# A change to a kernel

A Trainium2 kernel in raw Bass. Each change is traced through the code before it is run; then its result is given, and at the end why.

## The inputs

From the reference program:

~~~python
D_MODEL = 1024
BATCH = 1
SEQ = 512
DEPTH = 1
N_MIXERS = 2
N_META = 16
FOX_HEADS = 16
FOX_HEAD_DIM = D_MODEL // FOX_HEADS
FOX_Q_BLOCK = 128
HGRN_EXPAND = 128
HGRN_HEADS = D_MODEL // HGRN_EXPAND
HGRN_DK = HGRN_EXPAND
HGRN_DV = D_MODEL // HGRN_HEADS
HGRN_CHUNK = 64
FFN_HIDDEN = -(-8 * D_MODEL // (3 * 256)) * 256
N_FOX = (DEPTH + N_MIXERS - 1) // N_MIXERS
N_HGRN = DEPTH // N_MIXERS
EPS = 1e-6
CHUNK = 64
D_CONV = D_MODEL
CONV_K = 31
SSM_EXPAND = 2
D_INNER = SSM_EXPAND * D_MODEL
SSM_HEADDIM = 64
SSM_HEADS = D_INNER // SSM_HEADDIM
SSM_GROUPS = 4
SSM_HPG = SSM_HEADS // SSM_GROUPS
SSM_STATE = 128
SSM_CONV_K = 4
N_BRANCHES = 2
IN_GLU = 2 * D_CONV
IN_Z = D_INNER
IN_XBC = D_INNER + 2 * SSM_GROUPS * SSM_STATE
IN_DT = SSM_HEADS
IN_GATE = N_BRANCHES * D_MODEL
D_IN_PROJ = IN_GLU + IN_Z + IN_XBC + IN_DT + IN_GATE
MOE_GROUPS = 8
MOE_EXPERTS_PER_GROUP = 8
N_EXPERTS = MOE_GROUPS * MOE_EXPERTS_PER_GROUP
MOE_TOP_K = 2
D_FF_EXPERT = D_MODEL // 2
def setup_inputs(seed=0):
    out = dict(first_inputs(seed))
    for name, value in second_inputs(seed + 1).items():
        if name != "x":
            out[name + "_2"] = value
    return out
def setup_inputs(seed=0):
    import zlib
    import numpy as np
    out = dict(_drawn_inputs(seed))
    spreads = {}
    factors = {'attn_norm': 6.557,
     'ffn_norm': 3.544,
     'fox_q_norm': 8.0,
     'fox_k_norm': 8.0,
     'b_ada_2': 2.958,
     'norm1_g_2': 7.913,
     'cv_dw_b_2': 8.0,
     'cv_ln_g_2': 8.0,
     'cv_ln_b_2': 8.0,
     'ssm_conv_b_2': 8.0,
     'd_skip_2': 168.803,
     'ssm_norm_g_2': 8.0,
     'norm2_g_2': 6.317,
     'b_grp_2': 8.0,
     'b_er_2': 8.0,
     'final_g_2': 23.86}
    for name, (base, spread) in spreads.items():
        noise = np.random.default_rng([zlib.crc32(name.encode()), seed]).standard_normal(out[name].shape)
        drawn = base * np.exp(spread * noise) if base else spread * noise
        out[name] = jnp.asarray(drawn.astype(out[name].dtype))
    for name, factor in factors.items():
        out[name] = (out[name] * factor).astype(out[name].dtype)
    return out
~~~

## The kernel

This version passes the check below. Parts that the changes do not touch are left out, as marked.

~~~python
from collections import namedtuple
from contextlib import ExitStack
import numpy as np
import concourse.bass as bass
from concourse import mybir
F32 = mybir.dt.float32
U32 = mybir.dt.uint32
I32 = mybir.dt.int32
F32R = mybir.dt.float32r
ALU = mybir.AluOpType
ACT = mybir.ActivationFunctionType
AX = mybir.AxisListType.X
T = 512
NM = 16
# ... lines 15 to 25 left out
PARAM_COLS = [("attn_norm", 8), ("ffn_norm", 8), ("final_norm", 8), ("qg", 1), ("kg", 1), ("bf", 1), ("norm1", 8),
# ... lines 27 to 36 left out
PO, PN = offsets(PARAM_COLS)
NG = 6
# ... lines 39 to 57 left out
        self.ps, self.full, self.free = ps, full, free
# ... lines 59 to 73 left out
    def wait_ge(self, sem, value):
        if self.seen.get(id(sem), 0) < value:
            self.seen[id(sem)] = value
            self.engine.wait_ge(sem, value)
class Count:
    def __init__(self, sem):
        self.sem, self.n = sem, 0
    def next(self):
        self.n += 1
        return self.sem
# ... lines 84 to 101 left out
def bank_table(ps):
# ... lines 103 to 106 left out
    def norm(stage, j, skip=()):
# ... lines 108 to 118 left out
        for nt in range(4 * c, 4 * c + 4):
# ... lines 120 to 127 left out
    for c in range(2):
# ... lines 129 to 131 left out
        held = {ps("v", c, tt).bank for tt in range(4)}
        for kk in range(4):
            norm("v", 4 * c + kk, held)
        t("vs", c)
        ada(2 + c)
    for nt in range(8):
# ... lines 138 to 141 left out
    for nt in range(8):
# ... lines 143 to 147 left out
    ps.before = list(ps.count)
# ... lines 149 to 154 left out
    ps.turn = 0
    for nt in range(8):
        t("op", nt)
        if nt in (3, 5):
# ... lines 159 to 162 left out
        for nt in range(k0, k0 + nk):
# ... lines 164 to 167 left out
        for nt in range(8):
# ... lines 169 to 174 left out
    for q in range(4):
        for what, nt in conv_tiles(q):
            t(what, nt, skip=taps)
        if q == 0:
            t("dt", skip=taps)
        if q == 1:
            t("dtt", skip=taps)
    t("red", skip=taps)
    held = taps | {ps("red").bank}
    for tt in range(4):
        t("bt", tt, skip=held)
    t("eg", 0, skip=held)
    t("eg", 1, skip=held)
    t("acc", skip=held)
    for nt in range(2, NG):
        t("eg", nt, skip=held)
    t("xbc", 8)
    t("xbc", 9)
    t("ln")
    t("xbc", 10, skip={ps("ln").bank})
    t("lnb")
    held = {ps("xbc", 8 + j).bank for j in range(3)} | {ps("lnb").bank}
    t("xbc", 11, skip=held)
    held = {ps("xbc", 8 + j).bank for j in range(4)}
    t("sb", skip=held)
    for nt in range(8):
        t("co", nt, skip=held)
        if nt == 1:
# ... lines 203 to 213 stand in the diff
        t("yo", p)
        t("yd", p)
        t(*(("xbc", n) if g < 3 else ("eg", NG)))
        if g > 0:
# ... lines 218 to 222 left out
        t(*(("xbc", n + 1) if g < 3 else ("eg", NG + 1)))
# ... lines 224 to 226 left out
        if g < 3:
            t("xbc", n + 2)
            t("xbc", n + 3)
# ... lines 230 to 234 left out
    for nt in range(8):
        t("so", nt, skip={ps("rx").bank})
    for nt in range(8):
# ... lines 238 to 245 left out
    for tt in range(4):
        if tt == 2:
            t("pos")
        for half in range(2):
            t("tok", tt, half, "h2", skip={ps("pos").bank} if tt > 1 else ())
# ... lines 251 to 265 left out
def weight_table(a, RG, RR, wf, wdt, sem):
# ... lines 267 to 282 left out
    def rows(w, c0):
        ap = load((0, (8, 512), wrows(w, 0, 8, c0, 512))).rearrange("p (k n) -> p k n", k=8)
        for j in range(4):
            grans.append((len(loads) - 1, ap[:, 2 * j:2 * j + 2, :]))
# ... lines 287 to 291 left out
    def held(make, *args):
# ... lines 293 to 298 left out
    def tiles(*cols):
        ap = load(*[(1024 * i, (8, 128), wrows(a["w_in"], 0, 8, c, 128)) for i, c in enumerate(cols)])
        for i in range(len(cols)):
            grans.append((len(loads) - 1, ap[:, 1024 * i:1024 * (i + 1)].rearrange("p (k n) -> p k n", k=8)))
# ... lines 303 to 327 left out
        for nt in range(k0, k0 + n, 2):
# ... lines 329 to 350 left out
            by_tile.update(zip([("xbc", 8 + 4 * g + j) for j in range(4)], held(block, a["w_in"], 4096 + 512 * g)))
# ... lines 352 to 368 left out
    def whole(*key):
        u = ps(*key)
        out.append((u.full, u.n + 1))
# ... lines 372 to 374 left out
    for nt in range(8):
# ... lines 376 to 382 left out
        for nt in range(8):
            whole(what, nt)
    for half, (k0, nk) in enumerate(HALVES):
        for nt in range(k0, k0 + nk):
            whole("hg", nt)
            whole("hu", nt)
        for nt in range(8):
# ... lines 390 to 396 left out
    for nt in range(NG):
        whole("eg", nt)
    for nt in range(8, 12):
        whole("xbc", nt)
    for nt in range(8):
# ... lines 402 to 409 left out
    for nt in range(8):
        whole("mo", nt)
    return out
def build_program(nc, a):
    with ExitStack() as ctx:
        sem = {n: ctx.enter_context(nc.semaphore(n)) for n in DMA_SEMS + SEMS}
        osem = {n: ctx.enter_context(nc.semaphore("o_" + n)) for n in LOOP_SEMS}
        full = [ctx.enter_context(nc.semaphore(f"full{b}")) for b in range(8)]
        free = [ctx.enter_context(nc.semaphore(f"free{b}")) for b in range(8)]
        parts = {}
        for name, off, n in [(f"r{off}", off, n) for off, n in PARTS_AT] + [("ring_r", 32768 + 2 * WC, 2 * WC)]:
            with ExitStack() as under:
                if off:
                    under.enter_context(nc.sbuf_tensor("before_" + name, [128, off], F32))
                parts[name] = under.enter_context(nc.sbuf_tensor(name, [128, n], F32R))
        A = ctx.enter_context(nc.sbuf_tensor("arena", [128, 32768], F32))
        RG = ctx.enter_context(nc.sbuf_tensor("ring", [128, 4 * WC], F32))
        CS = ctx.enter_context(nc.sbuf_tensor("consts_sb", [128, CN], F32))
        PR = ctx.enter_context(nc.sbuf_tensor("params_sb", [128, PN], F32))
        SCR = ctx.enter_context(nc.sbuf_tensor("scr", [128, 1640], F32))
        CBM = ctx.enter_context(nc.sbuf_tensor("cbm", [128, 512], F32))
        ST = ctx.enter_context(nc.sbuf_tensor("stat", [128, 16], F32))
        PS = ctx.enter_context(nc.psum_tensor("ps", [128, 8, 512], F32))
        RR = parts["ring_r"]
        PSF = PS[:, :, :].rearrange("p a b -> p (a b)")
        ps = Banks(PS, full, free)
# ... lines 436 to 442 left out
        def pc(name, k):
            at, _ = PO[name]
            return PR[:, at + k:at + k + 1]
# ... lines 446 to 454 left out
        ident, ones, bones = C("ident"), C("ones"), C("bones")
# ... lines 456 to 462 left out
        ACC = [RST, CBM[:, 0:512]]
# ... lines 464 to 486 left out
        UW = T + 30
        u_rows, cv = view(8192, 8, UW), view(12528, 8, T)
        cvH, cvL = parts_at(8192, 8), parts_at(12528, 8)
        ymix = view(28672, 8, T)
        Bf, Cf, Bt = view(18432, 4, T), view(20480, 4, T), view(22528, 4, 512)
        RAW = [A[:, at:at + 515] for at in (24576, 25092, 16640)] + [SCR[:, 0:515]]
# ... lines 493 to 497 left out
        xsf, xdt, yT = view(8192, 4, T), view(10240, 4, 512), view(28672, 8, T)
# ... lines 499 to 554 left out
        for name, nk in [("x", 8), ("fn", 8), ("fin", 8), ("ln", 8)] + [(("gn", g), 4) for g in range(4)] + [("n2", 8)]:
# ... lines 556 to 560 left out
        diags = {name: i + 2 for i, name in enumerate(["x", "fn", "fin", "ln", ("gn", 0), ("gn", 1), ("gn", 2), ("gn", 3), "rx", "n2"])}
        on_dve = {"x": (0, 1, 3, 5, 7), "fn": (1, 3, 5, 7), "n1": tuple(range(8)), "ln": (1, 3, 5, 7), "y": tuple(range(1, 16, 2))}
        lows, n_lows = {}, {"lo_p": 0, "lo_d": 0}
        for name, nk in (("x", 8), ("fn", 8), ("n1", 8), ("ln", 8), ("y", 16)):
            for k in range(nk):
                which = "lo_d" if k in on_dve[name] else "lo_p"
                n_lows[which] += 1
                lows[name, k] = sem[which], n_lows[which]
# ... lines 569 to 600 left out
            return ap, s, before9[i % 9] + 16 * (i // 9 + 1)
        XN = Split(hnH, hnL, lambda k: lows["x", k])
        XO = Split(oH, oL, lambda k: (sem["o_lo"], k + 1))
        XF = Split(fH, fL, lambda k: lows["fn", k])
        XH = [Split(hidH, hidL, lambda k, k0=k0: (sem["hid_lo"], k0 + k + 1)) for k0, _ in HALVES]
# ... lines 606 to 611 stand in the diff
        def pe(e):
            w = Once(e)
            t_next = [0]
            def granule():
                t = t_next[0]
# ... lines 617 to 619 left out
            def tile(out, X, use, k0=0, first=True, last=True, between={}):
# ... lines 621 to 624 left out
                for k in range(nk):
                    if k in between:
                        between[k]()
                    w.wait_ge(*X.ready(k0 + k))
                    e.matmul(out, wh[:, k, :], X.hi[:, k0 + k, :], start=first and k == 0, stop=False)
                    e.matmul(out, wh[:, k, :], X.lo[:, k0 + k, :], start=False, stop=False)
                    m = e.matmul(out, wl[:, k, :], X.hi[:, k0 + k, :], start=False, stop=last and k == nk - 1)
# ... lines 632 to 635 left out
            def pair(uses, X, k0=0, first=True, last=True):
# ... lines 637 to 641 left out
                for k in range(nk):
                    w.wait_ge(*X.ready(k0 + k))
                    for use, (_, wh, wl) in zip(uses, gs):
                        e.matmul(use.ap, wh[:, k, :], X.hi[:, k0 + k, :], start=first and k == 0, stop=False)
                        e.matmul(use.ap, wh[:, k, :], X.lo[:, k0 + k, :], start=False, stop=False)
                        m = e.matmul(use.ap, wl[:, k, :], X.hi[:, k0 + k, :], start=False, stop=last and k == nk - 1)
                        if k == nk - 1:
                            m.then_inc(use.full if last else sem["gr_used"], 1)
            def filler(out, n):
                for _ in range(n):
                    e.matmul(out, ones[:, 0:64], CS[:, 0:256], start=True, stop=True)
# ... lines 653 to 656 left out
            def whole(*key, X, m=128, between={}):
                use = ps(*key)
                tile(use.ap[0:m], X, use, between=between)
            def sums_by_token(name, off=0):
# ... lines 661 to 667 left out
                for tt in range(4):
                    at = slice(off + 128 * tt, off + 128 * tt + 128)
                    for x in both[0]:
                        m = e.matmul(u.ap[:, tt:tt + 1], x[:, at], ones[:, 0:1], start=x is both[0][0], stop=x is both[0][1])
                    if many == 2:
# ... lines 673 to 675 left out
                        for x in both[1]:
                            m = e.matmul(out, x[:, at], ones[:, 0:1], start=False, stop=x is both[1][1])
                m.then_inc(u.full, 1)
                if name == "x":
                    u = ps("xq")
                    w.wait_ge(u.free, u.n)
                    for x in both[0]:
                        m = e.matmul(u.ap[0:NM, 0:1], x[:, 0:NM], ones[:, 0:1], start=x is both[0][0], stop=x is both[0][1])
                    m.then_inc(u.full, 1)
            def spread(name, *key):
# ... lines 686 to 688 left out
                e.matmul(u.ap, ones, RST[:, :T], start=True, stop=True).then_inc(u.full, 1)
# ... lines 690 to 712 left out
            def head_norm(stage, j):
                i = norm_at(stage, j)[0]
                if i is not None:
                    w.wait_ge(sem["nsq"], i + 1)
                    for seg, (s0, n) in enumerate(SEGL if i < 8 else SEGT):
                        u = ps("nm", i, seg)
                        w.wait_ge(u.free, u.n)
                        e.matmul(u.ap[:, :n], bones, TMP[i % 2][:, s0:s0 + n], start=True, stop=True).then_inc(u.full, 1)
# ... lines 721 to 725 left out
            e.matmul(u.ap[:, 0:NM], ones[0:NM, :], RST[0:NM, T:L], start=True, stop=True).then_inc(u.full, 1)
# ... lines 727 to 783 left out
            def scores(m):
                i, qt = divmod(m, 4)
                ln = NM + 128 * (qt + 1)
# ... lines 787 to 865 left out
            def conv_sum(k):
                u = ps("red")
                w.wait_ge(sem["cv"], k + 1)
# ... lines 869 to 895 left out
            whole("eg", 0, X=X1)
            whole("eg", 1, X=X1)
            conv_sum(4)
            conv_sum(5)
            u = ps("acc")
# ... lines 901 to 905 left out
            for nt in range(2, NG):
                whole("eg", nt, X=X1)
            conv_sum(6)
            conv_sum(7)
            whole("xbc", 8, X=X1)
            whole("xbc", 9, X=X1)
            sums_by_token("ln")
            whole("xbc", 10, X=X1, between={2: lambda: spread("ln", "lnb")})
            whole("xbc", 11, X=X1)
# ... lines 915 to 925 left out
            for nt in range(2, 8):
                whole("co", nt, X=XC)
# ... lines 928 to 947 left out
            for g in range(4):
                u = ps("cb", g)
                w.wait_ge(sem["bc"], 8)
                w.wait_ge(u.free, u.n)
                for c in range(4):
# ... lines 953 to 967 stand in the diff
                    w.wait_ge(sem["xd"], 3 * g + c + 1)
                    w.wait_ge(u.free, u.n)
                    e.matmul(u.ap, Bt[:, c, g * 128:(g + 1) * 128], XD[c % 2], start=True, stop=True).then_inc(u.full, 1)
                whole("z", 4 * g + 2, X=X1)
                pair_b(g, 0)
                n = 12 + 4 * g
                whole(*(("xbc", n) if g < 3 else ("eg", NG)), X=X1)
# ... lines 975 to 979 left out
                whole(*(("xbc", n + 1) if g < 3 else ("eg", NG + 1)), X=X1)
                whole("z", 4 * g + 3, X=X1)
                pair_b(g, 2)
                if g < 3:
                    for j in range(2, 4):
                        whole("xbc", n + j, X=X1)
# ... lines 986 to 997 left out
            for nt in range(8):
                whole("mo", nt, X=XM)
# ... lines 1000 to 1030 left out
            e.matmul(u.ap[:, 0:256], ones, PRE[:, 0:4, :].rearrange("p a b -> p (a b)"), start=False, stop=True)
            e.matmul(u.ap[:, 256:320], ones, PRE[:, 4, :], start=True, stop=True).then_inc(u.full, 1)
# ... lines 1033 to 1046 left out
            def rows(q):
                i = q % 2
                w.wait_ge(sem[f"xg{i}"], 16 * (q // 2 + 1))
                for half in range(2):
                    u = ps("mx", q, half)
                    w.wait_ge(u.free, u.n)
                    for j in range(4):
                        k = 4 * half + j
                        m = e.transpose(u.ap[:, j * 128:(j + 1) * 128], XG[i][:, k * 128:(k + 1) * 128], ident)
                    m.then_inc(u.full, 1)
# ... lines 1057 to 1133 left out
        def act(e):
# ... lines 1135 to 1149 left out
            def next_tile():
                used[0] += 1
                split_to(used[0] + 2)
            def evict(dst, u, func, src=None, **how):
                w.wait_ge(u.full, u.n + 1)
                return e.activation(dst, u.ap if src is None else src, func, **how).then_inc(u.free, 1)
# ... lines 1156 to 1195 left out
            e.dma_start(PR[:, :], a["params"]).then_inc(sem["param"], 16)
# ... lines 1197 to 1208 left out
            e.activation(SC, P("c"), ACT.Silu).then_inc(sem["sc"], 1)
# ... lines 1210 to 1251 left out
            for m in range(32 + 3):
                if m < 32:
                    ln = NM + 128 * (m % 4 + 1)
                    for hh in range(2):
                        pb, n = PB[m % 3][hh][:, :ln], 2 * m + hh
                        w.wait_ge(sem["pmax"], n + 1)
                        e.activation(pb, pb, ACT.Exp, bias=NMX[:, n:n + 1], accum_out=SUM[:, n:n + 1]).then_inc(sem["pexp"], 1)
                if 2 <= m < 34:
# ... lines 1260 to 1264 left out
                    evict(PT[m % 2][:, :, 0:at], u, ACT.Copy, src=PS[:, 4:6, 0:at])
                    u = ps("tm", m - 2)
                    evict(PTM[m % 2], u, ACT.Copy, src=cols(u.ap[0:NM, 0:256], 2))
# ... lines 1268 to 1275 left out
            for nt in range(8):
                next_tile()
# ... lines 1278 to 1287 left out
            def squares_fin(k):
                square_after(ps("fo", 1, k), "fin", k, hT[:, k, NM:L])
                square_row("fin", k, hT[:, k, NM:L], T, 1, pc("final_norm", k))
            for half, (k0, nk) in enumerate(HALVES):
                for nt in range(k0, k0 + nk):
                    next_tile()
                    if nt >= 4:
                        w.wait_ge(sem["hid_lo"], nt - 3)
                    evict(HTM[nt % 4], ps("hg", nt), ACT.Silu)
                    next_tile()
# ... lines 1298 to 1305 left out
                for i in range(16):
                    next_tile()
# ... lines 1308 to 1316 left out
            evict(ST[:, 8:12], u, ACT.Sqrt, src=u.ap[:, 0:4], scale=1.0 / D, bias=C("eps"))
            w.wait_ge(sem["x2"], 8)
            e.dma_start(a["x2_d"], x2).then_inc(sem["spill"], 16)
            for k in range(8):
                w.wait_ge(sem["n1"], k + 1)
                e.activation(n1H[:, k, :], TMP[k % 2][:, :T], ACT.Identity, bias=modcol(0, k)).then_inc(sem["n1_hi"], 1)
            def silu_bc(nt):
                w.wait_ge(sem["xbc"], nt + 1)
# ... lines 1325 to 1332 stand in the diff
                for nt in (2 * q, 2 * q + 1):
                    next_tile()
                    next_tile()
                    evict(u_rows[:, nt, 30:UW], ps("ua", nt), ACT.Sigmoid)
                if q >= 2:
# ... lines 1338 to 1342 left out
                for nt in (2 * q, 2 * q + 1):
                    raw_xbc(nt)
                w.wait_ge(sem["spill"], 16)
                for nt in (2 * q, 2 * q + 1):
                    next_tile()
                    evict(ymix[:, nt, :], ps("cg", nt), ACT.Sigmoid)
                if q == 0:
                    next_tile()
                    u = ps("dt")
                    evict(dtT, u, ACT.Identity, src=u.ap[0:32], bias=P("dtb", 0, 32))
                    e.activation(ALOG, ALOG, ACT.Exp).then_inc(sem["alog"], 1)
            for tt in range(4):
                evict(Bt[:, tt, :], ps("bt", tt), ACT.Copy)
            def early_gate(nt):
                next_tile()
# ... lines 1358 to 1360 left out
                evict(SGS[nt % 2], u, ACT.Sigmoid)
                w.wait_ge(u.free, u.n + 1)
                e.dma_start(a["sg_d"][:, nt, :], SGS[nt % 2]).then_inc(sem[f"sgs{nt % 2}"], 16)
            for nt in range(NG):
                early_gate(nt)
            evict(MEAN, ps("red"), ACT.Copy, scale=1.0 / D)
            next_tile()
            for k in range(8):
                if k == 4:
                    next_tile()
                w.wait_ge(sem["cvc"], k + 1)
                square_row("ln", k, cv[:, k, :], T)
            root(ps("ln"), "ln", D)
            next_tile()
            for k in range(9):
                if k == 4:
                    next_tile()
                if k < 8:
                    w.wait_ge(sem["cvn"], k + 1)
                    e.activation(cv[:, k, :], cv[:, k, :], ACT.Silu, scale=pc("lng", k), bias=pc("lnb", k)).then_inc(sem["cv_s"], 1)
                if k >= 1:
                    w.wait_ge(sem["cv_s"], k)
                    e.activation(cvH[:, k - 1, :], cv[:, k - 1, :], ACT.Copy).then_inc(sem["cv_hi"], 1)
            u = ps("sb")
            evict(TK[:, 1, :], u, ACT.Copy, src=u.ap[:, 0:128])
# ... lines 1386 to 1388 left out
            next_tile()
            next_tile()
            u = ps("sc")
            evict(TK[:, 2, :], u, ACT.Copy, src=u.ap[:, 0:128])
            next_tile()
# ... lines 1394 to 1396 left out
            for nt in range(3, 8):
                next_tile()
            u = ps("co", 7)
            w.wait_ge(u.free, u.n + 1)
            e.dma_start(a["ymix_d"], ymix).then_inc(sem["yspill"], 16)
# ... lines 1402 to 1412 left out
            def gate(p):
                if p >= 2:
                    w.wait_ge(sem["yg"], p - 1)
                evict(ZB[p % 2], ps("z", p), ACT.Silu)
            def silu_x(g, j):
                w.wait_ge(sem["xbc"], 8 + 4 * g + j + 1)
                e.activation(xsf[:, j, :], xsf[:, j, :], ACT.Silu).then_inc(sem["xs"], 1)
            def last_gate(nt):
                next_tile()
                u = ps("st", 3, 2)
                w.wait_ge(u.full, u.n + 1)
                evict(SG[:, nt, :], ps("eg", nt), ACT.Sigmoid)
# ... lines 1425 to 1428 left out
                root(ps("gn", g), ("gn", g), 512, early=g == 3)
            def store_y(g):
                w.wait_ge(sem["yl"], 4 * g + 4)
                e.dma_start(a["y01_d"][:, 4 * g:4 * g + 4, :], yT[:, 4 * g:4 * g + 4, :]).then_inc(sem[f"ysp{g}"], 16)
# ... lines 1433 to 1443 stand in the diff
                gate(4 * g)
                if g > 0:
                    silu_x(g, 2)
                    silu_x(g, 3)
                pair_a(g, 1)
                next_tile()
                gate(4 * g + 1)
                next_tile()
                pair_a(g, 2)
                if g < 3:
                    raw_xbc(12 + 4 * g)
                else:
                    last_gate(NG)
# ... lines 1457 to 1459 left out
                if g < 3:
                    raw_xbc(13 + 4 * g)
                else:
                    last_gate(NG + 1)
                next_tile()
                pair_a(g, 3)
                gate(4 * g + 3)
                if g < 3:
                    silu_x(g + 1, 0)
                    silu_x(g + 1, 1)
                    raw_xbc(14 + 4 * g)
                    raw_xbc(15 + 4 * g)
# ... lines 1472 to 1481 left out
            e.dma_start(SG[:, 0:NG, :], a["sg_d"][:, 0:NG, :]).then_inc(sem["sgb"], 16)
# ... lines 1483 to 1488 left out
            for c in range(2):
                for _ in range(8):
                    next_tile()
# ... lines 1492 to 1495 left out
            for nt in range(8):
                next_tile()
# ... lines 1498 to 1506 left out
            evict(LGT, u, ACT.Copy, src=u.ap[0:72])
            def by_token(tt, what):
                for half in range(2):
                    u = ps("tok", tt, half, what)
                    if what == "n2":
                        dst = n2t[tt % 2].rearrange("t (k p) -> t p k", k=8)[:, 64 * half:64 * half + 64, :]
                        evict(dst, u, ACT.Copy, src=u.ap.rearrange("t (p k) -> t p k", k=8))
# ... lines 1514 to 1533 left out
            def gate_half(ex):
# ... lines 1535 to 1539 left out
                e.activation(SL[ex % 2], cols(u.ap, 4)[:, :, 0:64], ACT.Silu).then_inc(sem["sl"], 1)
# ... lines 1541 to 1558 left out
            def block(at, done):
# ... lines 1560 to 1562 left out
                e.activation(SL[0], cols(PS[:, 2, :], 4)[:, :, 0:64], ACT.Silu).then_inc(osem["silu"], 1)
# ... lines 1564 to 1578 left out
        def dve(e):
            w = Once(e)
            d = Count(sem["dve_c"])
            def last():
                w.wait_ge(d.sem, d.n)
# ... lines 1584 to 1598 left out
            def add_squares(name, k, n=T, i=0):
# ... lines 1600 to 1604 left out
                acc = ACC[i][:, :n]
                e.tensor_tensor(acc, acc, square_of(name, k, i)[:, :n], ALU.add).then_inc(sem["sq_used"], 1)
            def low(name, k, dst, src, hi, hi_sem, value):
                w.wait_ge(hi_sem, value)
                e.tensor_tensor(dst, src, hi.bitcast(F32), ALU.subtract).then_inc(lows[name, k][0], 1)
# ... lines 1610 to 1618 left out
            def mod(n):
# ... lines 1620 to 1622 left out
                e.tensor_tensor(MOD[:, 4 * n:4 * n + 4], u.ap[:, 0:4], PR[:, o:o + 4], ALU.add).then_inc(u.free, 1)
# ... lines 1624 to 1660 left out
            def low_x(k):
                if k in on_dve["x"]:
                    low("x", k, hnL[:, k, :], TMP[k % 2][:, NM:L], hnH[:, k, :], sem["hn_hi"], k + 1)
            for k in range(8):
                if k >= 2:
                    w.wait_ge(*lows["x", k - 2])
                e.scalar_tensor_tensor(TMP[k % 2][:, NM:L], hT[:, k, NM:L], pc("attn_norm", k), ub.ap, ALU.mult, ALU.mult).then_inc(sem["hn"], 1)
                e.scalar_tensor_tensor(hnm[:, k, 0:NM], hT[:, k, 0:NM], pc("attn_norm", k), um.ap[:, 0:NM], ALU.mult, ALU.mult).then_inc(sem["hnm"], 1)
# ... lines 1669 to 1675 left out
            e.tensor_scalar(pc("qg", 0), pc("qg", 0), 0.125, None, ALU.mult).then_inc(d.next(), 1)
# ... lines 1677 to 1690 left out
            e.tensor_tensor_scan(cT, C("ones", 0, 16)[:, 0:1].broadcast_to([16, L]), FL[:, 1, :], 0.0, ALU.mult, ALU.subtract).then_inc(sem["cscan"], 1)
# ... lines 1692 to 1708 left out
            for m in range(32 + 3):
                if m < 32:
                    i, qt = divmod(m, 4)
                    ln = NM + 128 * (qt + 1)
# ... lines 1713 to 1717 left out
                    for hh in range(2):
                        pb, nck, at = PB[m % 3][hh], NCK[i % 2][:, hh, :], 1024 * hh
                        e.tensor_tensor(pb[:, 0:ln - 128], PSF[:, at:at + ln - 128], nck[:, 0:ln - 128], ALU.add).then_inc(d.next(), 1)
# ... lines 1721 to 1725 left out
                if m < 32:
                    last()
                    w.wait_ge(sem["sdone"], m + 1)
                    for hh in range(2):
                        n = 2 * m + hh
                        e.tensor_reduce(NMX[:, n:n + 1], PB[m % 3][hh][:, :ln], AX, ALU.max, negate=True).then_inc(sem["pmax"], 1)
# ... lines 1732 to 1749 left out
            def low_fn(k):
                if k in on_dve["fn"]:
                    low("fn", k, fL[:, k, :], TMP[k % 2][:, :T], fH[:, k, :], sem["fn_hi"], k + 1)
            for k in range(8):
                if k >= 2:
                    w.wait_ge(*lows["fn", k - 2])
                e.scalar_tensor_tensor(TMP[k % 2][:, :T], hT[:, k, NM:L], pc("ffn_norm", k), r, ALU.mult, ALU.mult).then_inc(sem["fn"], 1)
# ... lines 1757 to 1761 left out
            for half, (k0, nk) in enumerate(HALVES):
# ... lines 1763 to 1770 left out
                for nt in range(8):
# ... lines 1772 to 1776 left out
                    if half == 1:
                        w.wait_ge(u.free, u.n + 1)
                        e.tensor_scalar(x2[:, nt, :], hT[:, nt, NM:L], pc("final_norm", nt), None, ALU.mult).then_inc(sem["x2"], 1)
# ... lines 1780 to 1792 left out
            def low_n1(k):
                w.wait_ge(sem["n1_hi"], k + 1)
                e.scalar_tensor_tensor(n1L[:, k, :], TMP[k % 2][:, :T], modcol(0, k), n1H[:, k, :].bitcast(F32), ALU.add, ALU.subtract).then_inc(lows["n1", k][0], 1)
            for k in range(8):
                if k >= 2:
                    w.wait_ge(*lows["n1", k - 2])
# ... lines 1799 to 1804 left out
            def two_back():
                w.wait_ge(d.sem, d.n - 1)
            def short_conv(n, dsts, sums):
                for i in range(4):
                    for j, (dst, acc) in enumerate(zip(dsts, sums)):
                        nt = n + j
                        raw, s0 = RAW[nt % 4 if nt < 8 else nt % 2], PO["scw"][0] + 4 * (16 + nt if nt < 8 else nt - 8)
                        if i == 0:
                            u = ps("xbc", nt)
                            w.wait_ge(u.free, u.n + 1)
                            m = e.tensor_scalar(acc, raw[:, 0:T], PR[:, s0:s0 + 1], pc("scb", 16 + nt if nt < 8 else nt - 8), ALU.mult, ALU.add)
# ... lines 1816 to 1818 left out
                        m.then_inc(d.next() if i < 3 else sem["xbc"], 1)
# ... lines 1820 to 1822 left out
            for i in range(3):
                e.memset(RAW[i][:, 0:3], 0.0).then_inc(d.next(), 1)
            w.wait_ge(sem["n1_hi"], 8)
            for k in (6, 7):
                w.wait_ge(*lows["n1", k])
            e.memset(RAW[3][:, 0:3], 0.0).then_inc(d.next(), 1)
# ... lines 1829 to 1834 left out
            for q in range(4):
                pair = 2 * q, 2 * q + 1
                w.wait_ge(sem["uzero"], 1)
                for nt in pair:
                    ua, ub = ps("ua", nt), ps("ub", nt)
                    dst = u_rows[:, nt, 30:UW]
                    w.wait_ge(ua.free, ua.n + 1)
                    w.wait_ge(ub.full, ub.n + 1)
                    e.tensor_tensor(dst, dst, ub.ap, ALU.mult).then_inc(ub.free, 1)
                if q == 3:
                    short_conv(2 * q, [Cf[:, nt - 4, :] for nt in pair], accs)
                    w.wait_ge(sem["xbc"], 8)
                for i in range(31):
                    for nt, acc in zip(pair, accs):
                        w0 = PO["cvw"][0] + 31 * nt + i
                        if i == 0:
                            w.wait_ge(ps("ub", nt).free, ps("ub", nt).n + 1)
                            m = e.tensor_scalar(acc, u_rows[:, nt, 0:T], PR[:, w0:w0 + 1], pc("cvb", nt), ALU.mult, ALU.add)
                        else:
                            two_back() if i < 30 or nt % 2 == 0 else last()
                            m = e.scalar_tensor_tensor(acc if i < 30 else cv[:, nt, :], u_rows[:, nt, i:i + T], PR[:, w0:w0 + 1], acc, ALU.mult, ALU.add)
                        m.then_inc(d.next() if i < 30 else sem["cv"], 1)
                w.wait_ge(sem["cv"], 2 * q + 2)
# ... lines 1858 to 1868 left out
            w.wait_ge(sem["xbc"], 8)
            for j in range(2):
                e.sem_inc(ps("taps", j).free, 1)
            u = ps("acc")
# ... lines 1873 to 1877 left out
            w.wait_ge(sem["cv"], 8)
            for k in range(8):
                e.tensor_tensor(cv[:, k, :], cv[:, k, :], MEAN, ALU.subtract).then_inc(sem["cvc"], 1)
                if k >= 2:
                    add_squares("ln", k - 1)
            w.wait_ge(ps("acc").free, ps("acc").n + 1)
            for c in range(4):
                sl = slice(c * 128, (c + 1) * 128)
                e.tensor_tensor_scan(DT[:, 2, sl], C("ones", 0, 32), DT[:, 1, sl], 0.0, ALU.mult, ALU.add).then_inc(sem["acs"], 1)
            ub = ps("lnb")
            w.wait_ge(sem["cvc"], 8)
            r = factors(ps("ln"), ub, ST[:, 0:4])
            for k in range(10):
                if k < 8:
                    e.tensor_tensor(cv[:, k, :], cv[:, k, :], r, ALU.mult).then_inc(sem["cvn"], 1)
                if k == 8:
                    w.wait_ge(sem["cvn"], 8)
                    e.sem_inc(ub.free, 1)
# ... lines 1896 to 1901 stand in the diff
                w.wait_ge(u.full, u.n + 1)
                e.tensor_tensor(ymix[:, nt, :], ymix[:, nt, :], u.ap, ALU.mult).then_inc(u.free, 1)
                if nt == 1:
                    for name in ("sb", "sc"):
                        w.wait_ge(ps(name).free, ps(name).n + 1)
                    e.tensor_tensor(TK[:, 3, :], TK[:, 2, :], TK[:, 1, :], ALU.subtract).then_inc(sem["tk_d"], 1)
            def pair_a(g, i):
# ... lines 1909 to 1911 left out
                w.wait_ge(sem["cb"], g + 1)
                e.tensor_tensor(m, m, CB2, ALU.mult).then_inc(sem["mm"], 1)
            def pair_b(g, i):
                p = 4 * g + i
                eb, zb, y = EB[p % 3], ZB[i % 2], yT[:, p % 8, :]
                u, uz = ps("yo", p), ps("z", p)
                w.wait_ge(sem["mexp"], 2 * p + 2)
                w.wait_ge(u.full, u.n + 1)
                e.tensor_tensor(eb[:, 128:512], eb[:, 128:512], u.ap[:, 128:512], ALU.mult).then_inc(u.free, 1)
# ... lines 1921 to 1927 stand in the diff
                w.wait_ge(u2.free, u2.n + 1)
                e.tensor_tensor(y[:, 128:512], y[:, 128:512], eb[:, 128:512], ALU.add).then_inc(d.next(), 1)
                w.wait_ge(uz.free, uz.n + 1)
                last()
                e.tensor_tensor(y, y, zb, ALU.mult).then_inc(sem["yg"], 1)
            def group_norm(g):
# ... lines 1934 to 1936 left out
                r = factors(ps("gn", g), ub, ST[:, 0:4])
                for k in range(4):
                    p = 4 * g + k
                    w.wait_ge(sem["yg"], p + 1)
# ... lines 1941 to 1947 stand in the diff
            def states(g, c):
                u = ps("st", g, c)
                if c == 0:
                    w.wait_ge(u.full, u.n + 1)
                    e.tensor_copy(STS[0], u.ap).then_inc(u.free, 1)
                else:
                    before = ps("st", g, c - 1)
                    w.wait_ge(before.free, before.n + 1)
                    e.tensor_tensor(by8(STS[c]), by8(STS[c - 1]), per_head(4, c, g), ALU.mult).then_inc(d.next(), 1)
# ... lines 1957 to 1964 stand in the diff
                sm = cols(C("smask"), 1).broadcast_to([128, 4, 128])
                e.tensor_tensor(cols(CBM[:, :], 4), cols(u.ap, 4), sm, ALU.mult).then_inc(u.free, 1)
                w.wait_ge(u.free, u.n + 1)
                e.sem_inc(sem["cb"], 1)
# ... lines 1969 to 1987 left out
                if g < 3:
                    rows(g + 1, 0)
# ... lines 1990 to 1992 left out
                if g < 3:
                    rows(g + 1, 2)
# ... lines 1995 to 1997 left out
            for i in on_dve["y"]:
                src, hi, lo = (yT, yH[1], yL[1]) if i < 8 else (y01, yH[0], yL[0])
                low("y", i, lo[:, i % 8, :], src[:, i % 8, :], hi[:, i % 8, :], sem["y_hi"], i + 1)
            for nt in range(8):
                u = ps("so", nt)
                if nt < NG:
# ... lines 2004 to 2119 left out
            e.tensor_tensor_scan(INC, ones[:, 0:64], NB, 0.0, ALU.mult, ALU.add).then_inc(d.next(), 1)
# ... lines 2121 to 2168 left out
            def rows(q):
                i = q % 2
                if q >= 2:
                    u = ps("mh", 2 * q - 3)
                    w.wait_ge(u.full, u.n + 1)
                for half in range(2):
                    u = ps("mx", q, half)
                    w.wait_ge(u.full, u.n + 1)
                    e.tensor_copy(XT[i][:, 4 * half:4 * half + 4, :], cols(u.ap, 4)).then_inc(u.free, 1)
# ... lines 2178 to 2220 left out
        def pool(e):
# ... lines 2222 to 2229 left out
            def tiles(n):
                for _ in range(n):
                    used[0] += 1
                    split_to(used[0] + 2)
            used = [0]
            def low(dst, src, hi, hi_sem, value, done):
                w.wait_ge(hi_sem, value)
                e.tensor_tensor(dst, src, hi.bitcast(F32), ALU.subtract).then_inc(done, 1)
            def normed_low(name, nk, dst, src, hi, hi_sem):
                for k in range(nk):
                    if k not in on_dve[name]:
                        low(dst(k), src(k), hi(k), hi_sem, k + 1, lows[name, k][0])
            w.wait_ge(sem["const"], 16)
            for name in ("tok_d", "row0_d", "row1_d"):
                e.dma_start(a[name].rearrange("(p n) o -> p (n o)", p=128), ones[:, 0:OVER * BLK // 128].bitcast(U32)).then_inc(sem["ol"], 16)
            split_to(1)
            normed_low("x", 8, lambda k: hnL[:, k, :], lambda k: TMP[k % 2][:, NM:L], lambda k: hnH[:, k, :], sem["hn_hi"])
            split_to(3)
            tiles(8 + 1 + 8 + 8 + 8)
# ... lines 2249 to 2256 left out
            for m in range(32 + 3):
                if 1 <= m < 33:
                    ln = NM + 128 * ((m - 1) % 4 + 1)
                    w.wait_ge(sem["prec"], m)
                    for hh in range(2):
                        pb, n = PB[(m - 1) % 3][hh][:, :ln], 2 * (m - 1) + hh
# ... lines 2263 to 2265 left out
                if m >= 3 and (m - 3) % 4 == 3:
                    i = (m - 3) // 4
                    low(oL[:, i, :], gT[:, i, :], oH[:, i, :], sem["o_hi"], i + 1, sem["o_lo"])
            tiles(8)
            normed_low("fn", 8, lambda k: fL[:, k, :], lambda k: TMP[k % 2][:, :T], lambda k: fH[:, k, :], sem["fn_hi"])
            for k0, nk in HALVES:
                for nt in range(k0, k0 + nk):
# ... lines 2273 to 2281 stand in the diff
                for j in range(4):
                    nt = 4 * c + j
                    low(mL[:, nt, :], ymix2[:, nt, :], mH[:, nt, :], sem["m_hi"], nt + 1, sem["m_lo"])
            u = ps("so", 7)
            w.wait_ge(u.full, u.n + 1)
            e.dma_start(RW, a["rw"]).then_inc(sem["rw"], 16)
            tiles(8)
            def rows(q):
                i = q % 2
                if q >= 2:
                    u = ps("mx", q - 2, 1)
                    w.wait_ge(u.full, u.n + 1)
                e.indirect_dma_start(XG[i], None, a["n2_d"], bass.IndirectOffsetOnAxis(ap=TOKROW[:, q:q + 1], axis=0),
                                     bounds_check=T - 1, oob_is_err=False).then_inc(sem[f"xg{i}"], 16)
# ... lines 2296 to 2308 left out
            rows(0)
            rows(1)
            for n in range(NE + 2):
                if n % 2 == 0 and n + 4 < NE:
                    rows(n // 2 + 2)
# ... lines 2314 to 2328 left out
                e.sem_inc(osem["next"], 1)
            over_blocks(e, over_count(e), block)
        def sp(e):
            w = Once(e)
            pairs_after = dict(zip(ssd_load, ((0, 1, 2), (3,), (4, 5), (6, 7), (8, 9), (10, 11), (12, 13), (14, 15))))
            def spread(p):
# ... lines 2335 to 2338 left out
                else:
# ... lines 2340 to 2342 left out
                    for k in range(2):
                        w.wait_ge(sem[f"sgs{k}"], 16 * (NG // 2))
                done = sem[f"ab{p % 3}"]
                rows = a["acs_d"].rearrange("(o h) n -> o h n", o=1)
                e.dma_start(MB[p % 3], rows[:, 2 * p:2 * p + 2].broadcast_to([128, 2, T])).then_inc(done, 16)
                for hh in range(2):
                    e.dma_start(EB[p % 3][64 * hh:64 * hh + 64, :], a["acs_d"][2 * p + hh:2 * p + hh + 1].broadcast_to([64, T])).then_inc(done, 16)
            (dst, src), = loads[0].parts
            e.dma_start(dst[:, :, 0:256], src[:, :, 0:256]).then_inc(loads[0].slot, 16)
# ... lines 2352 to 2354 left out
            e.dma_start(dst[:, :, 256:512], src[:, :, 256:512]).then_inc(loads[0].slot, 16)
            for i, ld in enumerate(loads):
# ... lines 2357 to 2359 left out
                for dst, src in ld.parts if i else ():
                    e.dma_start(dst, src).then_inc(ld.slot, 16)
# ... lines 2362 to 2397 left out
            def block(at, done):
                loop_wait(e, osem["next"], done)
# ... lines 2400 to 2403 left out
                for name, dst in (("tok_d", LX), ("row0_d", LY[0:BLK]), ("row1_d", LY[BLK:2 * BLK])):
                    e.dma_start(dst, a[name].rearrange("(x j) o -> x j o", j=BLK)[bass.ds(at, 1)].rearrange("x j o -> (x j) o")).then_inc(osem["load"], 16)
# ... lines 2406 to 2411 left out
            e.sem_inc(osem["next"], 1)
            over_blocks(e, n, block)
            e.wait_ge(osem["next"], n + 1)
# ... lines 2415 to 2452 left out
    def put(name, v, rows=128):
# ... lines 2454 to 2508 left out
~~~

## The check

Each version is built for the chip and then run in the instruction-level simulator with its race detector on. The run must end, and the outputs must be finite and agree with the reference within bounds. A version can fail by a data race, a semaphore race, a deadlock, NaN or inf, wrong values, a read of memory that it has not written, or a refusal by the build. The simulator fills memory that was never written with NaN and refuses most reads of bytes that still belong to an earlier tile. The race detector takes semaphore waits and drains, with what follows from them, as order. Queue order serves between TensorE's matmuls and transposes, except in the row-tile case below; on another engine it does not order a compute instruction's write after an earlier compute instruction's read, whatever the distance. It also counts as data races, when nothing orders them, two engines on one PSUM bank and 32-partition quadrant, reads included; two matmuls from different row tiles of one tiling mode into one bank and quadrant; and two Pool instructions in which different Q7 cores both read or both write the same 16 partitions, the cores being counted from each operand's start partition. A wait on an engine's compute instruction covers its earlier compute instructions. Most reads of SBUF or PSUM bytes last written under another tensor's name are refused, padding included.

## Change 1, to the kernel above

~~~diff
--- before.py
+++ after.py
@@ -203,11 +203,15 @@
             t("sc", skip=held)
     for g in range(4):
         p, n = 4 * g, 12 + 4 * g
-        t("cb", g)
-        t("z", p)
-        t("z", p + 1)
+        skip = held if g == 0 else ()
+        t("cb", g, skip=skip)
+        t("z", p, skip=skip)
+        if g > 0:
+            t("z", p + 1)
         for c in range(4):
             t("xt", g, c)
+        if g == 0:
+            t("z", 1)
         for c in range(3):
             t("st", g, c)
         t("z", p + 2)
@@ -606,6 +610,11 @@
         X1 = Split(n1H, n1L, lambda k: lows["n1", k])
         XC = Split(cvH, cvL, lambda k: lows["ln", k])
         XM = Split(mH, mL, lambda k: (sem["m_lo"], k + 1))
+        def x_ready(p):
+            if p < 4:
+                u = ps("xbc", 8 + p)
+                return u.free, u.n + 1
+            return sem["xs"], p - 3
         def y_ready(k):
             return lows["y", k - 8 if k >= 8 else 8 + k]
         XY = [Split(yH[i], yL[i], lambda k, i=i: y_ready(8 * i + k)) for i in range(2)]
@@ -953,15 +962,18 @@
                     sl = slice(c * 128, (c + 1) * 128)
                     m = e.matmul(u.ap[:, sl], Bf[:, g, sl], Cf[:, g, sl], start=True, stop=True)
                 m.then_inc(u.full, 1)
-                for i in range(2):
-                    whole("z", 4 * g + i, X=X1)
+                whole("z", 4 * g, X=X1)
+                if g > 0:
+                    whole("z", 4 * g + 1, X=X1)
                 for c in range(4):
                     u = ps("xt", g, c)
                     w.wait_ge(u.free, u.n)
                     for j in range(4):
-                        w.wait_ge(sem["xs"], 4 * g + j + 1)
+                        w.wait_ge(*x_ready(4 * g + j))
                         m = e.transpose(u.ap[:, j * 128:(j + 1) * 128], xsf[:, j, c * 128:(c + 1) * 128], ident)
                     m.then_inc(u.full, 1)
+                if g == 0:
+                    whole("z", 1, X=X1)
                 for c in range(3):
                     u = ps("st", g, c)
                     w.wait_ge(ps("bt", 3).free, ps("bt", 3).n + 1)
@@ -1325,8 +1337,7 @@
                 x = (Bf, Cf)[nt // 4][:, nt % 4, :]
                 e.activation(x, x, ACT.Silu).then_inc(sem["bc"], 1)
             def raw_xbc(n):
-                if not 8 <= n < 12:
-                    next_tile()
+                next_tile()
                 evict(RAW[n % 4 if n < 8 else n % 2][:, 3:3 + T], ps("xbc", n), ACT.Copy)
             for q in range(4):
                 w.wait_ge(sem["uzero"], 1)
@@ -1433,11 +1444,9 @@
             for i in range(2):
                 w.wait_ge(sem[f"sgs{i}"], 16 * (NG // 2))
             w.wait_ge(ps("sb").free, ps("sb").n + 1)
-            for j0 in (0, 2):
-                for j in (j0, j0 + 1):
-                    raw_xbc(8 + j)
-                for j in (j0, j0 + 1):
-                    silu_x(0, j)
+            for j in range(4):
+                w.wait_ge(sem["xbc"], 8 + j + 1)
+                evict(xsf[:, j, :], ps("xbc", 8 + j), ACT.Silu)
             for g in range(4):
                 pair_a(g, 0)
                 next_tile()
@@ -1896,6 +1905,21 @@
                 if k - 2 in on_dve["ln"]:
                     j = k - 2
                     low("ln", j, cvL[:, j, :], cv[:, j, :], cvH[:, j, :], sem["cv_hi"], j + 1)
+            for n in (8, 10):
+                for i in range(4):
+                    for nt in (n, n + 1):
+                        u, acc = ps("xbc", nt), RAW[nt % 2][:, 3:3 + T]
+                        s0 = PO["scw"][0] + 4 * (nt - 8)
+                        if i == 0:
+                            w.wait_ge(sem["xbc"], n)
+                            w.wait_ge(u.full, u.n + 1)
+                            e.tensor_scalar(acc[:, 0:3], ones[:, 0:3], pc("scb", nt - 8), None, ALU.mult).then_inc(d.next(), 1)
+                            m = e.tensor_scalar(acc[:, 3:T], u.ap[:, 0:T - 3], PR[:, s0:s0 + 1], pc("scb", nt - 8), ALU.mult, ALU.add)
+                        else:
+                            two_back() if i > 1 or nt == n else last()
+                            dst = (u.ap if i == 3 else acc)[:, 3 - i:T]
+                            m = e.scalar_tensor_tensor(dst, u.ap[:, 0:T - 3 + i], PR[:, s0 + i:s0 + i + 1], acc[:, 3 - i:T], ALU.mult, ALU.add)
+                        m.then_inc(d.next() if i < 3 else sem["xbc"], 1)
             for nt in range(8):
                 u, ug = ps("co", nt), ps("cg", nt)
                 w.wait_ge(ug.free, ug.n + 1)
@@ -1921,7 +1945,9 @@
                 if p >= 8:
                     w.wait_ge(sem[f"ysp{p // 4 % 2}"], 16)
                 u2 = ps("yd", p)
-                w.wait_ge(sem["xs"], p + 1)
+                if p == 0:
+                    w.wait_ge(sem["yspill"], 16)
+                w.wait_ge(*x_ready(p))
                 w.wait_ge(u2.full, u2.n + 1)
                 e.scalar_tensor_tensor(y, xsf[:, i, :], pc("dsk", p), u2.ap, ALU.mult, ALU.add).then_inc(u2.free, 1)
                 w.wait_ge(u.free, u.n + 1)
@@ -1941,7 +1967,6 @@
                     e.scalar_tensor_tensor(yT[:, p % 8, :], yT[:, p % 8, :], pc("sng", p), r, ALU.mult, ALU.mult).then_inc(sem["yl"], 1)
                 w.wait_ge(sem["yl"], 4 * g + 4)
                 e.sem_inc(ub.free, 1)
-            w.wait_ge(sem["yspill"], 16)
             w.wait_ge(ps("co", 7).full, ps("co", 7).n + 1)
             def rows(g, j):
                 short_conv(8 + 4 * g + j, [xsf[:, j, :], xsf[:, j + 1, :]], [xsf[:, j, :], xsf[:, j + 1, :]])
@@ -1957,8 +1982,6 @@
                     w.wait_ge(u.full, u.n + 1)
                     last()
                     e.tensor_tensor(STS[c], STS[c], u.ap, ALU.add).then_inc(u.free, 1)
-            rows(0, 0)
-            rows(0, 2)
             for g in range(4):
                 u = ps("cb", g)
                 w.wait_ge(u.full, u.n + 1)
@@ -2273,9 +2296,13 @@
                     tiles(2)
                     low(hidL[:, nt - k0, :], HTM[nt % 4], hidH[:, nt - k0, :], sem["hid_hi"], nt + 1, sem["hid_lo"])
                 tiles(16)
-            tiles(33 + NG)
-            normed_low("ln", 8, lambda k: cvL[:, k, :], lambda k: cv[:, k, :], lambda k: cvH[:, k, :], sem["cv_hi"])
-            tiles(8 + 32 + 2)
+            tiles(33 + NG + 3)
+            for k in range(8):
+                if k == 4:
+                    tiles(1)
+                if k not in on_dve["ln"]:
+                    low(cvL[:, k, :], cv[:, k, :], cvH[:, k, :], sem["cv_hi"], k + 1, lows["ln", k][0])
+            tiles(8 + 30)
             normed_low("y", 16, lambda i: yL[1 - i // 8][:, i % 8, :], lambda i: (yT, y01)[i // 8][:, i % 8, :], lambda i: yH[1 - i // 8][:, i % 8, :], sem["y_hi"])
             for c in range(2):
                 tiles(8)
~~~

### Trace

1. The hunks, in order.
- Bank table: "cb" 0 and "z" 0 skip `held`; "z" 1 moves after the four "xt" uses for g = 0.
- New `x_ready(p)`: `u.free` of ("xbc", 8+p) for p < 4, else `sem["xs"]` at p − 3.
- `pe`: "z" 1 moves behind the group-0 transposes, which now wait on `x_ready`.
- `raw_xbc`: `next_tile()` becomes unconditional.
- `act`: `raw_xbc(8..11)` and `silu_x(0, j)` give way to a Silu `evict` from the "xbc" bank into `xsf`.
- `dve`: a new short convolution for nt = 8..11 reads PSUM, sums in `RAW[nt % 2][:, 3:515]` and writes tap 3 into `u.ap`.
- `pair_b`: waits on `x_ready(p)`, and on "yspill" at p = 0.
- The "yspill" wait after `group_norm` is removed.
- `rows(0, 0)` and `rows(0, 2)` are removed.
- `pool`: the tile counts around the "ln" lows are regrouped.

2. Semaphore counts. Do "xbc" and "xs" still reach the awaited values? Tiles 0..7 bring "xbc" to 8. The new block increments at i == 3, for nt = 8, 9 (values 9, 10) and nt = 10, 11 (values 11, 12), the same four increments as the removed `rows` calls. `act` waits for 9..12 at j = 0..3. `silu_x(1, 0)` waits for 8+4+0+1 = 13, the first increment of `rows(1, 0)`. "xs" loses four increments: `silu_x(1, 0)` now gives 1 and `x_ready(4)` asks 4 − 3 = 1; `x_ready(15)` asks 12, and three groups of four give 12. Each "xbc" bank still gets one `free` increment, from the Silu `evict`. The counts agree.

3. Tile counts. `raw_xbc` is no longer called with 8..11, so the dropped condition changes no call. In `pool` the old sum is 33+6+42 = 81 and the new one is 42+1+38 = 81. `pe` issues 8+30 tiles from "co" 0 up to "so": 8 "co", 16 "z", 12 "xbc", 2 "eg". At the "ln" lows `pool` is no further ahead than `act`, which calls `next_tile()` before the squares, at k == 4, after `root` and at k == 4 again. The body of `split_to` is left out.

4. The `d` chain, n = 8, with d.n = x on entry. i = 0, nt = 8: the 3-column write gives x+1, the main write x+2. nt = 9: x+3 and x+4. i = 1, nt = 8: `two_back()` waits for x+3, which covers both writes of nt = 8; it gives x+5. i = 1, nt = 9: `last()` waits for x+5; it gives x+6. i = 2: nt = 8 waits x+5 and gives x+7; nt = 9 waits x+6 and gives x+8. i = 3: nt = 8 waits x+7, its own tap 2; nt = 9 also finds d.n = x+8, since tap 3 increments "xbc", and waits x+7 only. Tap 2 of nt = 9 is x+8, so nothing printed orders its write of `acc[:, 1:T]` before tap 3 reads `acc[:, 0:T]`, two instructions later. Is this gap new? `short_conv` has the same shape, but its wait lines 1816 to 1818 are left out. The printed 31-tap loop closes exactly this case: `two_back() if i < 30 or nt % 2 == 0 else last()`, so the last tap of the second row waits with `last()`. The new line `two_back() if i > 1 or nt == n else last()` uses `last()` only at i = 1. At i = 3, nt = 9 the wait is one short. The Trainium skill's page "VectorE: DVE Perf Modes" warns that the drain does not make a same-engine read-after-write safe without a semaphore, though it notes that one intervening op removed the staleness on the chip; the detector accepts only waits and drains.

5. Can another wait close the gap? Between tap 2 of nt = 9 and tap 3 of nt = 9 the engine issues `two_back()` (x+7), tap 3 of nt = 8, and `two_back()` again, which `Once` drops as already seen. No wait names x+8 or a later vector instruction. There is also a second conflict: tap 2 reads `u.ap[:, 0:T-1]` and tap 3 writes `u.ap[:, 0:T]`, a write after an earlier read, which queue order does not cover on this engine by the stated rule. Both conflicts hold on every schedule, and repeat at nt = 11.

6. Reuse of `RAW` at n = 10. `w.wait_ge(sem["xbc"], n)` waits for 10, tap 3 of nt = 9, before `RAW[0]` and `RAW[1]` are overwritten; closed. At n = 8 the wait for 8 covers the reads by `short_conv`. The zero columns 0:3 stay untouched. `raw_xbc(12)` later overwrites `RAW[0]` on `act` after its wait for "xbc" 12.

7. Values and operands. Tap i adds w_i · u[t−3+i] to columns 3−i..T−1, and columns 0:3 start as the bias, which equals the zero-padded form. Tap 3 reads and writes `u.ap[:, 0:T]` at the same offset. Each instruction has at most one PSUM tensor input, and the PSUM write is fp32; the Trainium skill's page "PSUM — Partial Sum Buffer" allows one PSUM tensor input and 4-byte writes. `act` reads a bank only after its "xbc" increment, when the vector engine has finished with it for that row.

8. The moved "yspill" wait. `xsf` (8192 onward) was written by `dve` after "yspill"; now `act` writes it after issuing the `ymix` spill, having waited on ("co", 7) `free`, which follows every "co" matmul reading `cvH` at 8192. `yT` shares 28672 with `ymix`, and `pair_b` waits for "yspill" at p = 0 before its first write of `y`. The writers of `xdt` and `STS` placement are in lines left out.

9. Banks and deadlock. "cb" 0 and "z" 0 skip the four "xbc" banks, so `pe` does not stall on them early; later uses wait on `free`, which `act` gives after "co" 7 and the vector block, neither of which needs later `pe` work. The new block sits before the "co" products and needs ("xbc", 11) `full`, issued before the "co" tiles. `act` runs `gate(4 * g + 1)` for "z" 1 after `pair_a(0, 1)`; which banks "xt" and "z" 1 receive depends on the allocator, which is left out. No printed cycle appears.

10. Weighing. Counts, values and operand rules close on the printed lines. The fault found is the short wait at i = 3 for nt = 9 and 11: tap 3 reads `RAW[1]` and writes its PSUM bank with no wait covering tap 2. It is present on every schedule and is reached before the group loop, ahead of any possible bank cycle there. The forecast is a data race.

Verdict before the run: it fails with a data race (chance of passing: 14 in 100).

### Result

The version failed with a data race.

~~~text
RaceCondition: Single-core race (core 0)
READ(arena) without proper synchronization with prior op WRITE(arena) which is DVE instruction #789, but this READ is only synchronized with DVE instructions through #788.
Prior Instruction I-14438 : DVE TensorScalarPtr wait:S[dve_c]>=426 out=[dt.float32@arena_set+25096:[[32768, 128], [1, 511]]] in=[dt.float32@ps_set+1536:[[4096, 128], [1, 511]], dt.float32@params_sb_set+313:[[981, 128], [1, 1]], dt.float32@arena_set+25096:[[32768, 128], [1, 511]]] op0=AluOpType.mult reverse0=False op1=AluOpType.add reverse1=False apply_transpose=False is_tensor_scalar_addr=False is_scalar_tensor_tensor=True is_tensor_tensor_scan=False negate_second_output=False  update:S[dve_c]++1
Current Instruction I-14441 : DVE TensorScalarPtr out=[dt.float32@ps_set+1536:[[4096, 128], [1, 512]]] in=[dt.float32@ps_set+1536:[[4096, 128], [1, 512]], dt.float32@params_sb_set+314:[[981, 128], [1, 1]], dt.float32@arena_set+25095:[[32768, 128], [1, 512]]] op0=AluOpType.mult reverse0=False op1=AluOpType.add reverse1=False apply_transpose=False is_tensor_scalar_addr=False is_scalar_tensor_tensor=True is_tensor_tensor_scan=False negate_second_output=False  update:S[xbc]++1
~~~

## Trying a fix

Steps 4 and 5 found this. DVE #789 is tap 2 of tile 9, writing from arena 25096; I-14441 is tap 3, reading from 25095, synchronized only through #788. The odd row's last tap needs `last()`; correcting the shared choice also mends tile 11.

~~~diff
--- before.py
+++ after.py
@@ -1917,5 +1917,5 @@
                             m = e.tensor_scalar(acc[:, 3:T], u.ap[:, 0:T - 3], PR[:, s0:s0 + 1], pc("scb", nt - 8), ALU.mult, ALU.add)
                         else:
-                            two_back() if i > 1 or nt == n else last()
+                            two_back() if i == 2 or nt == n else last()
                             dst = (u.ap if i == 3 else acc)[:, 3 - i:T]
                             m = e.scalar_tensor_tensor(dst, u.ap[:, 0:T - 3 + i], PR[:, s0 + i:s0 + i + 1], acc[:, 3 - i:T], ALU.mult, ALU.add)
~~~

At i = 3 the odd row now waits for x+8, which is its own tap 2, so both the read of `acc` and the write over the PSUM columns that tap 2 read are ordered. The other waits stay as traced. The awaited increment has already been issued, so no deadlock or changed count arises. The remaining risk is a later fault the first one hid, in the moved "yspill" wait, the bank order or the tile counts, which rest partly on left-out lines; a pass is likelier. Chance of passing: 80 in 100.

The patched version passed the check.

The run confirms that `last()` at i = 3 of the odd row orders tap 3 after tap 2, in both passes of the block; the patched version was not run on a chip. It is a cure: one real wait, on x+8, replaces one that `Once` dropped. No other tap's wait changes, and tap 3 of the even row may still be in flight. The direct sum from PSUM is kept whole.

## Why change 1 failed

The rule that decides is the check's: between vector instructions only semaphore waits, drains and what follows from them count as order. Before the change these tiles went through `short_conv` by way of `rows(0, 0)` and `rows(0, 2)`; its waits between taps are left out, and they passed. Harm on a chip is unclear: the Trainium skill's page "VectorE: DVE Perf Modes" reports stale same-engine reads between consecutive ops, and that one intervening op, present here, removed them.

The trace in hindsight. Steps 4 and 5 decided it, and the run bears them out.

The second conflict of step 5, tap 3 writing `u.ap` after tap 2 read it, is not named in the message; the same `last()` closes it.

Step 3 rested on the left-out `split_to`, step 8 on the left-out writers of `xdt` and `STS` placement, step 9 on the left-out allocator. The patched version differs from the failing one in one line and passed, which settles these doubts for the check.

To carry over. Where two interleaved chains on one engine are ordered by a "two back" count, recount at the step whose increment goes to another semaphore: the count stands still there, so "two back" falls one short of the second chain's own previous step. That step needs a wait on the latest value, unless another wait or a drain already orders it.
